# A change to a kernel

A Trainium2 kernel in raw Bass. Each change is traced through the code before it is run; then its result is given, and at the end why.

## The inputs

From the reference program:

~~~python
D_MODEL = 1024
BATCH = 1
SEQ = 4096
DEPTH = 1
CHUNK = 64
D_MIX = D_MODEL
D_SSM = D_MIX // 2
SSM_GROUP = 16
SSM_GROUPS = D_SSM // SSM_GROUP
SSM_STATE = 64
D_ATTN = D_MIX - D_SSM
HEAD_DIM = 64
N_Q_HEADS = D_ATTN // HEAD_DIM
N_KV_HEADS = 2
Q_PER_KV = N_Q_HEADS // N_KV_HEADS
WINDOW = 128
WINDOW_CHUNKS = WINDOW // CHUNK
NUM_BUCKETS = 32
MAX_DISTANCE = 128
RMS_EPS = 1e-6
NEG_INF = -1e30
KV_WIDTH = N_KV_HEADS * HEAD_DIM
SPLITS = (D_SSM, 2 * D_SSM, 2 * D_SSM + D_ATTN, 2 * D_SSM + D_ATTN + KV_WIDTH, 2 * D_SSM + D_ATTN + 2 * KV_WIDTH)
D_IN = 2 * D_SSM + D_ATTN + 2 * KV_WIDTH + D_ATTN
kernel_name = "hymba_s5_swa_sink_hybrid"
_drawn_inputs = setup_inputs
def setup_inputs(seed: int = 0) -> dict:
    key = jax.random.key(seed)
    ks = jax.random.split(key, 18)
    f32 = jnp.float32
    nrm = lambda k, shp, sc: jax.random.normal(k, shp, f32) * sc
    x = jax.random.normal(ks[0], (BATCH, SEQ, D_MODEL), f32)
    norm_g = 1.0 + nrm(ks[1], (DEPTH, D_MODEL), 0.02)
    w_in = nrm(ks[2], (DEPTH, D_MODEL, D_IN), D_MODEL ** -0.5)
    ssm_lambda_re = -0.5 + nrm(ks[3], (DEPTH, SSM_GROUPS, SSM_STATE), 0.01)
    ssm_lambda_im = (jnp.pi * jnp.arange(SSM_STATE, dtype=f32))[None, None, :] + nrm(ks[4], (DEPTH, SSM_GROUPS, SSM_STATE), 0.01)
    ssm_log_dt = jax.random.uniform(ks[5], (DEPTH, SSM_GROUPS), f32, math.log(1e-3), math.log(1e-1))
    ssm_b_re = nrm(ks[6], (DEPTH, SSM_GROUPS, SSM_STATE, SSM_GROUP), (2 * SSM_GROUP) ** -0.5)
    ssm_b_im = nrm(ks[7], (DEPTH, SSM_GROUPS, SSM_STATE, SSM_GROUP), (2 * SSM_GROUP) ** -0.5)
    ssm_c_re = nrm(ks[8], (DEPTH, SSM_GROUPS, SSM_GROUP, SSM_STATE), SSM_STATE ** -0.5)
    ssm_c_im = nrm(ks[9], (DEPTH, SSM_GROUPS, SSM_GROUP, SSM_STATE), SSM_STATE ** -0.5)
    ssm_d = nrm(ks[10], (DEPTH, D_SSM), 1.0)
    ssm_glu_w = nrm(ks[11], (DEPTH, D_SSM, D_SSM), D_SSM ** -0.5)
    ssm_glu_b = nrm(ks[12], (DEPTH, D_SSM), 0.01)
    attn_sinks = nrm(ks[13], (DEPTH, N_Q_HEADS), 0.5)
    rel_bias = nrm(ks[14], (NUM_BUCKETS, N_Q_HEADS), 0.1)
    w_out = nrm(ks[15], (DEPTH, D_MIX, D_MODEL), D_MIX ** -0.5)
    final_norm_g = 1.0 + nrm(ks[16], (D_MODEL,), 0.02)
    return {"x": x, "norm_g": norm_g, "w_in": w_in,
            "ssm_lambda_re": ssm_lambda_re, "ssm_lambda_im": ssm_lambda_im, "ssm_log_dt": ssm_log_dt,
            "ssm_b_re": ssm_b_re, "ssm_b_im": ssm_b_im, "ssm_c_re": ssm_c_re, "ssm_c_im": ssm_c_im,
            "ssm_d": ssm_d, "ssm_glu_w": ssm_glu_w, "ssm_glu_b": ssm_glu_b,
            "attn_sinks": attn_sinks, "rel_bias": rel_bias, "w_out": w_out, "final_norm_g": final_norm_g}
def setup_inputs(seed=0):
    import zlib
    import numpy as np
    out = dict(_drawn_inputs(seed))
    spreads = {}
    factors = {'norm_g': 8.0,
     'ssm_lambda_re': 64.0,
     'ssm_lambda_im': 32.072,
     'ssm_log_dt': 33.352,
     'ssm_b_re': 45.496,
     'ssm_b_im': 45.56,
     'ssm_c_re': 45.312,
     'ssm_c_im': 45.736,
     'ssm_glu_b': 64.0,
     'attn_sinks': 8.0,
     'rel_bias': 8.0,
     'final_norm_g': 8.198}
    for name, (base, spread) in spreads.items():
        noise = np.random.default_rng([zlib.crc32(name.encode()), seed]).standard_normal(out[name].shape)
        drawn = base * np.exp(spread * noise) if base else spread * noise
        out[name] = __import__('jax').numpy.asarray(drawn.astype(out[name].dtype))
    for name, factor in factors.items():
        out[name] = (out[name] * factor).astype(out[name].dtype)
    return out
~~~

## The kernel

This version passes the check below. Parts that the changes do not touch are left out, as marked.

~~~python
import math
from contextlib import ExitStack
import numpy as np
import concourse.bass as bass
from concourse import mybir
F32 = mybir.dt.float32
F16 = mybir.dt.float16
I32 = mybir.dt.int32
ALU = mybir.AluOpType
ACT = mybir.ActivationFunctionType
AX = mybir.AxisListType.X
ABSMAX = bass.bass_isa.ReduceOp.absmax
ds = bass.ds
P = 128
SEQ, D = 4096, 1024
KT = D // P
D_SSM, GROUP, STATE = 512, 16, 64
GROUPS = D_SSM // GROUP
HEADS, HD = 8, 64
CHUNK = 64
BUCKETS, MAX_DISTANCE = 32, 128
EPS = 1e-6
NEG_INF = -1e30
D_IN = 2304
U0, GS0, Q0, K0, V0, GA0 = 0, 512, 1024, 1536, 1664, 1792
STEP = P // GROUP
NCH = SEQ // STEP
LINE = 192
# ... lines 29 to 42 left out
class Chain:
    def __init__(self, eng, sem, base=0):
        self.eng, self.sem, self.base, self.n = eng, sem, base, 0
    def link(self, ins):
        self.n += 1
        ins.then_inc(self.sem, 1)
        self.eng.wait_ge(self.sem, self.base + self.n)
class Layer:
# ... lines 51 to 53 left out
        self.ws = d("ws", [GROUPS, P, 5 * P])
        self.lines = d("lines", [HEADS, CHUNK, LINE])
        self.u_rows = d("u_rows", [SEQ, D_SSM])
        self.q_t = d("q_t", [P, SEQ // CHUNK, 4, CHUNK])
        self.k_t = d("k_t", [P, CHUNK + SEQ])
        self.v_rows = d("v_rows", [CHUNK + SEQ, P])
        self.gs_t = d("gs_t", [4, P, SEQ])
        self.ga_t = d("ga_t", [4, P, SEQ])
        self.y_t = d("y_t", [D_SSM, STEP, NCH])
    def sb(self, ctx, name, shape, dt=F32):
        return ctx.enter_context(self.nc.sbuf_tensor(f"{self.stage}_{name}", shape, dt))
    def ps(self, ctx, name, shape, dt=F32):
        return ctx.enter_context(self.nc.psum_tensor(f"{self.stage}_{name}", shape, dt))
    def sem(self, ctx, *names):
        got = [ctx.enter_context(self.nc.semaphore(f"{self.stage}_{n}")) for n in names]
        return got if len(got) > 1 else got[0]
    def build(self):
        self.stage = "all"
        with ExitStack() as ctx:
            self.ident = self.sb(ctx, "ident", [P, P])
            self.theta_hi = self.sb(ctx, "theta_hi", [P, GROUPS])
            self.theta_lo = self.sb(ctx, "theta_lo", [P, GROUPS])
            self.rho = self.sb(ctx, "rho", [P, GROUPS])
            self.bias_all = self.sb(ctx, "bias_all", [P, 2, 4, P])
# ... lines 78 to 120 stand in the diff
            ct_done, c_ready, pw_ready, g_ready, ca_ready, bb_ready, wt_done, w_copied, w_swapped, k_done, k_copied = \
# ... lines 122 to 131 stand in the diff
                def load(dst, src, sem=loaded):
                    sp.dma_start(dst, src).then_inc(sem, 16)
                    n_loads[0] += 1
                with nc.allow_non_contiguous_dma(reason="small transposed parameters"):
                    for half in (slice(0, H2), slice(H2, P)):
# ... lines 137 to 140 left out
                    load(b0[0:H2], re)
                    load(b0[H2:P], im)
                    load(b0s[0:H2], im)
                    load(b0s[H2:P], re)
                    load(skip[:, :], i["ssm_d"][0].rearrange("(g h) -> h g", h=GROUP))
                    cre, cim = (i[n][0].rearrange("(a g) h p -> (g h) a p", a=4) for n in ("ssm_c_re", "ssm_c_im"))
# ... lines 147 to 152 stand in the diff
                sp.wait_ge(w2_ready, 1)
                sp.dma_start(self.ws[:, :, 4 * P:5 * P].rearrange("g p c -> p g c"),
                             w2[:, :, :, :].rearrange("p g l h -> p g (l h)")).then_inc(stored, 16)
                sp.wait_ge(kpad_ready, 1)
                for j in range(STEP):
# ... lines 158 to 168 stand in the diff
                nc.scalar.activation(s("dt"), s("ldt"), ACT.Exp).then_inc(dt_ready, 1)
                act.wait_ge(arg_ready, 1)
                nc.scalar.activation(s("mag"), s("decay"), ACT.Exp).then_inc(decay_ready, 1)
                act.wait_ge(reduced, 1)
                nc.scalar.activation(s("sin"), s("ang"), ACT.Sin)
# ... lines 174 to 180 stand in the diff
                tt = lambda o, a, b, op: c.link(nc.vector.tensor_tensor(o, a, b, op))
                ts = lambda o, a, x, y, op0, op1: c.link(nc.vector.tensor_scalar(o, a, x, y, op0, op1))
# ... lines 183 to 192 stand in the diff
                tt(s("phi"), s("lim"), s("dt"), M)
                nc.vector.tensor_scalar(s("turns"), s("phi"), 1.0 / TWO_PI, None, M).then_inc(arg_ready, 1)
                v.wait_ge(arg_ready, 1)
                ts(s("whole"), s("turns"), ROUND, ROUND, A, S)
                stt(s("ang"), s("whole"), -C1, s("phi"), M, A)
                stt(s("ang"), s("whole"), -C2, s("ang"), M, A)
                stt(s("ang"), s("whole"), -C3, s("ang"), M, A)
                nc.vector.tensor_scalar(s("ang"), s("ang"), 3.1415925, -3.1415925, ALU.min, ALU.max).then_inc(reduced, 1)
                v.wait_ge(reduced, 1)
# ... lines 202 to 238 left out
                nc.vector.tensor_tensor(pw[:, STEP, 1], s("a"), s("b"), A).then_inc(pw_ready, 1)
# ... lines 240 to 243 left out
                nc.vector.tensor_tensor(bb[:, :, :], bb[:, :, :], tv[:, :, :], A).then_inc(bb_ready, 1)
# ... lines 245 to 248 left out
                for j in range(STEP):
# ... lines 250 to 252 left out
                    if j < STEP - 1:
                        tt(g_in[:, :, j, :], g_in[:, :, j, :], tv[:, :, :], A)
                nc.vector.tensor_tensor(g_in[:, :, j, :], g_in[:, :, j, :], tv[:, :, :], A).then_inc(g_ready, 1)
                for l in range(STEP + 1):
                    tt(ca[:, :, l, :], c1[:, :, :], over_h(pw[:, l, 0]), M)
                    tt(tv[:, :, :], c2[:, :, :], over_h(pw[:, l, 1]), M)
                    if l < STEP:
# ... lines 260 to 281 stand in the diff
                nc.gpsimd.memset(self.ident[:, :], 0.0).then_inc(ident_set, 1)
                g.wait_ge(ident_set, 1)
                nc.gpsimd.affine_select(out=self.ident[:, :], in_=self.ident[:, :], compare_op=ALU.not_equal, fill=1.0,
                                        base=0, pattern=[[-1, P]], channel_multiplier=1).then_inc(ident_ready, 1)
                g.wait_ge(pw_ready, 1)
                for t in range(STEP):
                    c.link(nc.gpsimd.tensor_tensor(w2[:, :, t, :], c2[:, :, :], over_h(pw[:, t + 1, 0]), ALU.mult))
                    c.link(nc.gpsimd.tensor_tensor(tp[:, :, :], c1[:, :, :], over_h(pw[:, t + 1, 1]), ALU.mult))
# ... lines 290 to 295 stand in the diff
                pe.wait_ge(c_loaded, 64)
                for v in range(2):
# ... lines 298 to 303 stand in the diff
                        pe.wait_ge(w_swapped, q - 1)
                    for a in range(4):
                        last = nc.tensor.transpose(in_ps[:, q % 2, a, :],
                                                   g_in[:, 4 * q + a].rearrange("p j h -> p (j h)"), self.ident[:, :])
                    last.then_inc(wt_done, 1)
                pe.wait_ge(ca_ready, 1)
                for q in range(GROUPS // 4):
                    if q >= 2:
                        pe.wait_ge(k_copied, q - 1)
                    for a in range(4):
                        g = 4 * q + a
# ... lines 315 to 441 stand in the diff
        ACCS = 3
        seen = {"d": 0, "a": 0}
        nth = []
        for e, _, _ in order:
            nth.append(seen[e])
            seen[e] += 1
        per = {"d": ND, "a": NA}
        with ExitStack() as ctx:
# ... lines 450 to 457 left out
            stage = {e: self.sb(ctx, f"stage_{e}", [P, 2, BLK]) for e in "da"}
# ... lines 459 to 461 left out
            squares, mean_ready, rstd_ready, xs_ready, t_done, hi_ready, lo_ready, acc_done = self.sem(
                ctx, "squares", "mean_ready", "rstd_ready", "xs_ready", "t_done", "hi_ready", "lo_ready", "acc_done")
            moved = {e: self.sem(ctx, f"moved_{e}") for e in "da"}
            stored = {e: [self.sem(ctx, f"stored_{e}{n}") for n in range(2)] for e in "da"}
            x_rows = i["x"][0].rearrange("(t p) d -> t p d", p=P)
            def load_x(sp, T, par):
                sp.wait_ge(xs_ready, T + 1)
                sp.dma_start(x_in[:, par, :], x_rows[ds(T, 1)].rearrange("a p d -> p (a d)")).then_inc(x_loaded[par], 16)
# ... lines 470 to 472 left out
            def dve_mean(v, T, par):
                v.wait_ge(squares, T + 1)
                nc.vector.tensor_scalar(stat[:, par, 1:2], stat[:, par, 0:1], 1.0 / D / X_SCALE ** 2, EPS / X_SCALE ** 2,
                                        ALU.mult, ALU.add).then_inc(mean_ready, 1)
# ... lines 477 to 483 left out
            def pe_transposes(pe, T, par):
                pe.wait_ge(xs_ready, T + 3)
                pe.wait_ge(lo_ready, T + 1)
                for k in range(KT):
                    last = nc.tensor.transpose(t_ps[:, par, k, :], xs[:, par, k * P:(k + 1) * P], self.ident[:, :])
                last.then_inc(t_done, 1)
            def act_hi(act, T, par, t, bp):
                act.wait_ge(t_done, T + 3)
                nc.scalar.copy(x_hi[:, bp, :, t * P:(t + 1) * P], t_ps[:, par]).then_inc(hi_ready, 1)
            def dve_lo(v, T, par, t, bp):
                v.wait_ge(hi_ready, T + 1)
                nc.vector.tensor_tensor(x_lo[:, bp, :, t * P:(t + 1) * P], t_ps[:, par], x_hi[:, bp, :, t * P:(t + 1) * P],
                                        ALU.subtract).then_inc(lo_ready, 1)
# ... lines 497 to 506 left out
            def _(sp):
                sp.sem_inc(q_stored, 16)
                for e in "da":
                    for n in range(2):
                        sp.sem_inc(stored[e][n], 16)
                def body(b, bp, more):
                    pos = b * BLK
                    for n, (e, kind, col) in enumerate(order):
                        if more and n % 4 == 0 and n < 16:
                            load_x(sp, (b + 1) * TILES + n // 4, n // 4 % 2)
                        if kind == "q" and col < Q - 1:
# ... lines 518 to 524 stand in the diff
                            continue
                        if kind == "k":
                            dst = self.k_t[:, ds(pos + CHUNK, BLK)]
                        elif kind == "u":
                            dst = self.u_rows[ds(pos + col * P, P), :]
                        elif kind == "v":
# ... lines 531 to 537 stand in the diff
                for n in range(2):
                    sp.wait_ge(stored["d"][n], 16 + 16 * NB * (ND - Q) // 2)
                    sp.wait_ge(stored["a"][n], 16 + 16 * NB * NA // 2)
            @block.scalar
            def _(act):
# ... lines 543 to 546 left out
                def body(b, bp, more):
                    for n, (e, kind, col) in enumerate(order):
                        if e == "a":
                            act.wait_ge(acc_done, len(order) * b + n + 1)
                            act.wait_ge(stored["a"][nth[n] % 2], 16 * (b * (NA // 2) + nth[n] // 2 + 1))
                            nc.scalar.activation(stage["a"][:, nth[n] % 2, :], acc[:, n % ACCS, :], ACT.Silu,
                                                 scale=self.unscale[:, 0:1]).then_inc(moved["a"], 1)
# ... lines 554 to 562 left out
            def _(v):
                v.sem_inc(moved["d"], ND)
                v.sem_inc(lo_ready, 2)
# ... lines 566 to 568 left out
                def body(b, bp, more):
                    for n, (e, kind, col) in enumerate(order):
                        if e == "d":
# ... lines 572 to 578 left out
                            else:
                                v.wait_ge(stored["d"][nth[n] % 2], 16 * (b * ((ND - Q) // 2) + (nth[n] - Q) // 2 + 1))
                                nc.vector.tensor_scalar(stage["d"][:, nth[n] % 2, :], acc[:, n % ACCS, :],
                                                        self.unscale[:, 0:1], None, ALU.mult).then_inc(moved["d"], 1)
# ... lines 583 to 591 left out
            def _(g):
                g.sem_inc(xs_ready, 2)
                def body(b, bp, more):
                    if more:
                        for t in range(TILES):
                            pool_scale(g, (b + 1) * TILES + t, t % 2)
                blocks(g, lambda T: pool_scale(g, T, T % 2), body)
            @block.tensor
            def _(pe):
                pe.sem_inc(t_done, 2)
                def body(b, bp, more):
                    pe.wait_ge(lo_ready, TILES * (b + 1) + 2)
                    for n, (e, kind, col) in enumerate(order):
                        p = n - ACCS
                        if p >= 0:
                            pe.wait_ge(moved[order[p][0]], per[order[p][0]] * (b + 1) + nth[p] + 1)
                        else:
                            p += len(order)
                            pe.wait_ge(moved[order[p][0]], per[order[p][0]] * b + nth[p] + 1)
                        out = acc[:, n % ACCS, :]
                        parts = ((x_hi, self.w_hi), (x_hi, self.w_lo), (x_lo, self.w_hi))
                        steps = [(k, x, w) for k in range(KT) for x, w in parts]
                        if kind == "v":
# ... lines 615 to 627 stand in the diff
                            pe_transposes(pe, (b + 1) * TILES + n // 4, n // 4 % 2)
                blocks(pe, lambda T: pe_transposes(pe, T, T % 2), body)
    def attention(self):
        nc, i, self.stage = self.nc, self.i, "attention"
        PAIRS = SEQ // P
        with ExitStack() as ctx:
# ... lines 634 to 665 left out
            def _(sp):
                def step(n, slot, at):
                    if has(at, 0):
                        if has(at, 4):
                            sp.wait_ge(scored, n - 3)
                        pos, sem = n * P, qk_loaded[slot]
# ... lines 672 to 675 left out
                    if has(at, 2):
# ... lines 677 to 679 left out
                        pos, sem = (n - 2) * P, vg_loaded[o]
# ... lines 681 to 686 left out
            def _(pe):
                def step(n, slot, at):
                    par = slot % 2
                    if has(at, 0):
# ... lines 691 to 693 left out
                        for kv in range(2):
                            rows = slice(64 * kv, 64 * kv + 64)
                            for e in range(2):
                                for pair in range(2):
                                    c = (2 * e + pair) * P
                                    last = nc.tensor.matmul(s_ps[:, par, kv, c:c + P],
# ... lines 700 to 781 left out
            def _(g):
                def step(n, slot, at):
                    if has(at, 1):
                        before = (slot + 3) % 4
                        g.wait_ge(inv_ready, n)
                        nc.gpsimd.tensor_tensor(s[:, before], s[:, before],
                                                m[:, before, 0, :].unsqueeze(2).to_broadcast([P, 8, P]), ALU.mult).then_inc(normed, 1)
                pipeline(g, step)
    def ssm_scan(self):
        nc, i, self.stage = self.nc, self.i, "ssm_scan"
        BLKS = NCH // P
# ... lines 793 to 796 left out
                rows = self.sb(tctx, "rows", [P, 2, STEP * D_SSM])
# ... lines 798 to 805 left out
                def _(sp):
                    for b in range(BLKS):
                        if b >= 2:
                            sp.wait_ge(grouped_a, b - 1)
                            sp.wait_ge(grouped_d, b - 1)
                        sp.dma_start(rows[:, b % 2, :], src[b]).then_inc(rows_in[b % 2], 16)
                @block.gpsimd
                def _(g):
                    nc.gpsimd.iota(kk[:, :], pattern=[[1, NCH]], base=0, channel_multiplier=0,
                                   allow_small_or_imprecise_dtypes=True).then_inc(counted, 1)
                    g.wait_ge(counted, 1)
# ... lines 817 to 851 left out
                def _(act):
                    mover(act, 0, nc.scalar.copy, moved_a, grouped_a)
                @block.vector
                def _(v):
                    mover(v, 1, nc.vector.tensor_copy, moved_d, grouped_d)
# ... lines 857 to 888 left out
            def _(sp):
                def step(n, slot, at):
                    if has(at, 0):
                        if has(at, 4):
                            sp.wait_ge(y_done, n - 3)
                        sp.dma_start(w[:, slot], self.ws[ds(n, 1)].rearrange("a p (v c) -> p (a v) c", v=5)).then_inc(w_in[slot], 16)
                    if has(at, 3):
                        sp.wait_ge(y_moved, n - 2)
                        o = (slot + 1) % 2
                        for t in range(STEP):
                            sp.dma_start(y_dst[ds(n - 3, 1), t].rearrange("a h k -> h (a k)"),
                                         ys[t * GROUP:(t + 1) * GROUP, o, :]).then_inc(y_out[o], 16)
                pipeline(sp, step)
                for n in range(2):
                    sp.wait_ge(y_out[n], 16 * STEP * GROUPS // 2)
# ... lines 904 to 992 left out
            def _(g):
                for par in range(2):
                    nc.gpsimd.memset(pc[:, par, 0:1], 0.0).then_inc(zeroed, 1)
                    nc.gpsimd.memset(psn[:, par, 0:1], 0.0).then_inc(zeroed, 1)
                g.wait_ge(zeroed, 4)
                def step(n, slot, at):
                    o = (slot + 1) % 2
                    if has(at, 1):
                        g.wait_ge(scanned, n)
                        if has(at, 3):
                            g.wait_ge(y_done, n - 2)
                        nc.gpsimd.tensor_tensor(pc[:, o, 1:], z[:, o, :], cos[:, o, :], ALU.mult)
                        nc.gpsimd.tensor_tensor(psn[:, o, 1:], z[:, o, :], sin[:, o, :], ALU.mult).then_inc(spread, 1)
                pipeline(g, step)
    def out_projection(self):
        nc, i, self.stage = self.nc, self.i, "out_projection"
        BLK = 512
# ... lines 1010 to 1175 left out
            def _(g):
                def step(n, par, at):
                    if has(at, 0):
                        if has(at, 2):
                            g.wait_ge(out_done, 4 * (n - 1))
                        nc.gpsimd.tensor_copy(cat[:, par, 4:8, :], self.y_attn[:, :, ds(n * BLK, BLK)]).then_inc(attn_copied, 1)
                    if has(at, 1):
                        for t in range(4):
                            g.wait_ge(mean_ready, (n - 1) * 4 + t + 1)
                            nc.gpsimd.tensor_tensor(stat[:, t % 2, 2:3], stat[:, t % 2, 1:2], self.minus_half[:, :],
                                                    ALU.pow).then_inc(rstd_ready, 1)
                pipeline(g, step)
_INS = ["x", "norm_g", "w_in", "ssm_lambda_re", "ssm_lambda_im", "ssm_log_dt", "ssm_b_re", "ssm_b_im", "ssm_c_re",
        "ssm_c_im", "ssm_d", "ssm_glu_w", "ssm_glu_b", "attn_sinks", "rel_bias", "w_out", "final_norm_g"]
def kernel(**inputs):
# ... lines 1191 to 1196 left out
    for name, a in given.items():
        arrays[f"in_{name}"] = a
        ins[name] = nc.dram_tensor(f"in_{name}", a.shape, mybir.dt.from_np(a.dtype), kind="ExternalInput").ap()
# ... lines 1200 to 1203 left out
~~~

## The check

Each version is built for the chip and then run in the instruction-level simulator with its race detector on. The run must end, and the outputs must be finite and agree with the reference within bounds. A version can fail by a data race, a semaphore race, a deadlock, NaN or inf, wrong values, a read of memory that it has not written, or a refusal by the build. The simulator fills memory that was never written with NaN and refuses most reads of bytes that still belong to an earlier tile.

## Change 1, to the kernel above

~~~diff
--- before.py
+++ after.py
@@ -78,43 +78,56 @@
             self.bias_first = self.sb(ctx, "bias_first", [P, 2, 4, P])
             self.sink = self.sb(ctx, "sink", [P, 8])
             self.minus_half = self.sb(ctx, "minus_half", [P, 1])
-            self.ssm_parameters()
-            self.bias_tables()
             with ExitStack() as wctx:
-                self.w_hi = self.sb(wctx, "w_hi", [P, KT, D_IN], F16)
-                self.w_lo = self.sb(wctx, "w_lo", [P, KT, D_IN], F16)
+                self.w_parts = self.sb(wctx, "w_parts", [P, KT + 2, D_IN])
+                parts = self.w_parts[:, :, :].bitcast(F16)
+                self.w_hi, self.w_lo = parts[:, :, 0:D_IN], parts[:, :, D_IN:]
                 self.unscale = self.sb(wctx, "unscale", [P, 2])
-                self.split_w_in()
+                self.preparation()
                 self.in_projection()
             self.y_attn = self.sb(ctx, "y_attn", [P, 4, SEQ])
             self.attention()
             self.ssm_scan()
             self.out_projection()
-    def ssm_parameters(self):
-        nc, i, self.stage = self.nc, self.i, "ssm_parameters"
+    def preparation(self):
+        nc, i, self.stage = self.nc, self.i, "preparation"
         with ExitStack() as ctx:
             sb = lambda n, s: self.sb(ctx, n, s)
             H2 = P // 2
-            small = sb("small", [P, 32, GROUPS])
-            row = {}
+            spare = self.w_parts[:, 0:2, :].rearrange("p a m -> p (a m)")
+            wide = [P, GROUPS, GROUP]
+            WIDE = GROUPS * GROUP
+            row, taken = {}, [0]
+            def in_spare(n):
+                taken[0] += n
+                return spare[:, taken[0] - n:taken[0]]
+            small = in_spare(32 * GROUPS).rearrange("p (n g) -> p n g", g=GROUPS)
+            c_nat = in_spare(8 * P).rearrange("p (v a c) -> p v a c", v=2, a=4)
+            b0, b0s, tv, tp = (in_spare(WIDE).rearrange("p (g h) -> p g h", h=GROUP) for _ in range(4))
             def s(name):
                 return small[:, row.setdefault(name, len(row)), :]
             pw = sb("pw", [P, STEP + 1, 2, GROUPS])
-            b0, b0s = sb("b0", [P, GROUPS, GROUP]), sb("b0s", [P, GROUPS, GROUP])
-            bb, bbs = sb("bb", [P, GROUPS, GROUP]), sb("bbs", [P, GROUPS, GROUP])
-            c_nat = sb("c_nat", [P, 2, 4, P])
-            c1, c2 = sb("c1", [P, GROUPS, GROUP]), sb("c2", [P, GROUPS, GROUP])
-            tv, tp = sb("tv", [P, GROUPS, GROUP]), sb("tp", [P, GROUPS, GROUP])
+            bb, bbs = sb("bb", wide), sb("bbs", wide)
+            c1, c2 = sb("c1", wide), sb("c2", wide)
             g_in = sb("g_in", [P, GROUPS, STEP, GROUP])
             ca = sb("ca", [P, GROUPS, STEP + 1, GROUP])
             w2 = sb("w2", [P, GROUPS, STEP, GROUP])
-            w_in = sb("w_in_ssm", [P, GROUPS, 2, P])
+            w_in = sb("w_in_ssm", [P, 2, 4, 2, P])
             kpad = sb("kpad", [GROUP, GROUPS, (2 * STEP - 1) * GROUP])
             skip = sb("skip", [GROUP, GROUPS])
             skip_eye = sb("skip_eye", [GROUP, GROUPS, GROUP])
+            table = sb("table", [BUCKETS, HEADS])
+            hot = sb("hot", [BUCKETS, LINE])
+            line = sb("line", [HEADS, LINE])
+            zeros = sb("zeros", [P, P])
+            gain = sb("gain", [P, KT])
+            most = sb("most", [P, KT])
+            gain_scaled = sb("gain_scaled", [P, KT])
+            top = sb("top", [P, 4])
             ct_ps = self.ps(ctx, "ct_ps", [P, 2, 4, P])
             in_ps = self.ps(ctx, "in_ps", [P, 2, 4, P])
             k_ps = self.ps(ctx, "k_ps", [P, 2, 4, P])
+            line_ps = self.ps(ctx, "line_ps", [P, 512])
             loaded, c_loaded, ident_set, ident_ready, dt_ready, decay_ready, reduced, trig_ready, dve, pool = self.sem(
                 ctx, "loaded", "c_loaded", "ident_set", "ident_ready", "dt_ready", "decay_ready", "reduced",
                 "trig_ready", "dve", "pool")
@@ -122,10 +135,23 @@
                 self.sem(ctx, "ct_done", "c_ready", "pw_ready", "g_ready", "ca_ready", "bb_ready", "wt_done", "w_copied",
                          "w_swapped", "k_done", "k_copied")
             kpad_ready, w2_ready, stored, arg_ready = self.sem(ctx, "kpad_ready", "w2_ready", "stored", "arg_ready")
+            w_stored = [self.sem(ctx, f"w_stored{n}") for n in range(2)]
+            bias_loaded, line_done, line_ready, lines_out, bias_in, bias_ready, zeroed, padded, masked = self.sem(
+                ctx, "bias_loaded", "line_done", "line_ready", "lines_out", "bias_in", "bias_ready", "zeroed", "padded",
+                "masked")
+            g_loaded, most_ready, gained, top_ready, all_ready, scale_ready, hi_ready, lo_ready = self.sem(
+                ctx, "g_loaded", "most_ready", "gained", "top_ready", "all_ready", "scale_ready", "hi_ready", "lo_ready")
+            w_loaded = [self.sem(ctx, f"w_loaded{k}") for k in range(KT)]
+            w_rows = i["w_in"][0].rearrange("(k p) m -> k p m", p=P)
             n_loads = [0]
-            wide = [P, GROUPS, GROUP]
             def over_h(x):
                 return x.unsqueeze(2).to_broadcast(wide)
+            def column_parts():
+                same = lambda a, b: (lambda x: x[:, a:b],) * 2
+                def heads(a):
+                    return (lambda x: x[:, a:a + 512].rearrange("p (v r d) -> p r v d", v=2, r=4),
+                            lambda x: x[:, a:a + 512].rearrange("p (r v d) -> p r v d", v=2, r=4))
+                return same(U0, Q0), heads(Q0), same(K0, GA0), heads(GA0)
             block = ctx.enter_context(nc.Block())
             @block.sync
             def _(sp):
@@ -147,6 +173,36 @@
                     for v, (x, y) in enumerate(((cre, cim), (cim, cre))):
                         sp.dma_start(c_nat[:, v, :, 0:H2], x).then_inc(c_loaded, 16)
                         sp.dma_start(c_nat[:, v, :, H2:P], y).then_inc(c_loaded, 16)
+                    sp.dma_start(gain[:, :], i["norm_g"][0].rearrange("(k p) -> p k", p=P)).then_inc(g_loaded, 16)
+                sp.dma_start(table[:, :], i["rel_bias"]).then_inc(bias_loaded, 16)
+                sp.dma_start(hot[:, :], i["one_hot"]).then_inc(bias_loaded, 16)
+                for k in range(KT):
+                    sp.dma_start(self.w_parts[:, k + 2, :], w_rows[k]).then_inc(w_loaded[k], 16)
+                sink = i["attn_sinks"][0].rearrange("(k p r) -> r k p", k=2, p=2)
+                with nc.allow_non_contiguous_dma(reason="sinks, one by one"):
+                    for r in range(2):
+                        for e in range(2):
+                            for k in range(2):
+                                sp.dma_start(self.sink[64 * r:64 * r + 64, 4 * k + 2 * e:4 * k + 2 * e + 2],
+                                             sink[r, k].partition_broadcast(64)).then_inc(padded, 16)
+                sp.wait_ge(zeroed, 1)
+                sp.dma_start(self.k_t[:, 0:CHUNK], zeros[:, 0:CHUNK]).then_inc(padded, 16)
+                sp.dma_start(self.v_rows[0:CHUNK, :], zeros[0:CHUNK, :]).then_inc(padded, 16)
+                sp.wait_ge(line_ready, 1)
+                sp.dma_start(self.lines, line[:, :].unsqueeze(1).to_broadcast([HEADS, CHUNK, LINE])).then_inc(lines_out, 16)
+                sp.wait_ge(lines_out, 16)
+                for kv in range(2):
+                    for r in range(2):
+                        rows = slice(64 * r, 64 * r + 64)
+                        for e, c0, key, n in ((1, 0, 0, P), (0, 0, 64, 64), (0, 64, 0, 64)):
+                            src = bass.AP(self.lines.tensor, self.lines.offset + (kv * 4 + r) * CHUNK * LINE + 63 + key,
+                                          [[LINE - 1, 64], [2 * CHUNK * LINE, 2], [1, n]])
+                            sp.dma_start(self.bias_all[rows, kv, 2 * e:2 * e + 2, c0:c0 + n], src).then_inc(bias_in, 16)
+                for q in range(GROUPS // 4):
+                    sp.wait_ge(w_copied, q + 1)
+                    sp.wait_ge(w_swapped, q + 1)
+                    sp.dma_start(self.ws[4 * q:4 * q + 4, :, 0:2 * P].rearrange("g p c -> p g c"),
+                                 w_in[:, q % 2].rearrange("p g v c -> p g (v c)")).then_inc(w_stored[q % 2], 16)
                 sp.wait_ge(ca_ready, 1)
                 sp.dma_start(self.ws[:, :, 3 * P:4 * P].rearrange("g p c -> p g c"),
                              ca[:, :, 1:, :].rearrange("p g l h -> p g (l h)")).then_inc(stored, 16)
@@ -158,11 +214,10 @@
                     lo = (STEP - 1 - j) * GROUP
                     sp.dma_start(self.ws[:, j * GROUP:(j + 1) * GROUP, 2 * P:3 * P].rearrange("g h c -> h g c"),
                                  kpad[:, :, lo:lo + P]).then_inc(stored, 16)
-                sp.wait_ge(w_copied, GROUPS // 4)
-                sp.wait_ge(w_swapped, GROUPS // 4)
-                sp.dma_start(self.ws[:, :, 0:2 * P].rearrange("g p c -> p g c"),
-                             w_in[:, :, :, :].rearrange("p g v c -> p g (v c)")).then_inc(stored, 16)
-                sp.wait_ge(stored, 16 * (STEP + 3))
+                sp.wait_ge(stored, 16 * (STEP + 2))
+                for n in range(2):
+                    sp.wait_ge(w_stored[n], 16 * GROUPS // 8)
+                sp.wait_ge(padded, 16 * (8 + 2))
             @block.scalar
             def _(act):
                 act.wait_ge(loaded, 16 * n_loads[0])
@@ -174,7 +229,18 @@
                 nc.scalar.activation(s("sin_half"), s("ang"), ACT.Sin, scale=0.5).then_inc(trig_ready, 1)
                 for q in range(GROUPS // 4):
                     act.wait_ge(wt_done, q + 1)
-                    nc.scalar.copy(w_in[:, 4 * q:4 * q + 4, 0, :], in_ps[:, q % 2]).then_inc(w_copied, 1)
+                    if q >= 2:
+                        act.wait_ge(w_stored[q % 2], 16 * (q // 2))
+                    nc.scalar.copy(w_in[:, q % 2, :, 0, :], in_ps[:, q % 2]).then_inc(w_copied, 1)
+                act.wait_ge(w2_ready, 1)
+                act.wait_ge(scale_ready, 1)
+                for k in range(KT):
+                    if k >= 2:
+                        act.wait_ge(lo_ready, k - 1)
+                    for frm, to in column_parts():
+                        last = nc.scalar.activation(to(self.w_hi[:, k, :]), frm(self.w_parts[:, k + 2, :]), ACT.Identity,
+                                                    scale=gain_scaled[:, k:k + 1])
+                    last.then_inc(hi_ready, 1)
             @block.vector
             def _(v):
                 c = Chain(v, dve)
@@ -183,10 +249,15 @@
                 stt = lambda o, a, x, b, op0, op1: c.link(nc.vector.scalar_tensor_tensor(
                     out=o, in0=a, scalar=x, in1=b, op0=op0, op1=op1))
                 M, A, S = ALU.mult, ALU.add, ALU.subtract
+                nc.vector.memset(self.minus_half[:, :], -0.5)
+                nc.vector.memset(zeros[:, :], 0.0).then_inc(zeroed, 1)
+                c.link(nc.vector.memset(kpad[:, :, 0:(STEP - 1) * GROUP], 0.0))
                 v.wait_ge(ct_done, 1)
                 for half, sign in ((slice(0, H2), 1.0), (slice(H2, P), -1.0)):
                     ts(c1[half].rearrange("p (a g) h -> p a (g h)", a=4), ct_ps[half, 0], sign, None, M, ALU.bypass)
                 ts(c2[:, :, :].rearrange("p (a g) h -> p a (g h)", a=4), ct_ps[:, 1], -1.0, None, M, ALU.bypass)
+                v.wait_ge(line_done, 1)
+                nc.vector.tensor_copy(line[:, :], line_ps[0:HEADS, 0:LINE]).then_inc(line_ready, 1)
                 v.wait_ge(loaded, 16 * n_loads[0])
                 v.wait_ge(dt_ready, 1)
                 tt(s("decay"), s("lre"), s("dt"), M)
@@ -260,22 +331,51 @@
                         tt(ca[:, :, l, :], ca[:, :, l, :], tv[:, :, :], A)
                 nc.vector.tensor_tensor(ca[:, :, l, :], ca[:, :, l, :], tv[:, :, :], A).then_inc(ca_ready, 1)
                 for q in range(GROUPS // 4):
+                    v.wait_ge(w_loaded[q], 16)
+                    nc.vector.tensor_reduce(most[:, q:q + 1], self.w_parts[:, q + 2, :], AX, ALU.max,
+                                            apply_absolute_value=True).then_inc(most_ready, 1)
                     v.wait_ge(wt_done, q + 1)
                     v.wait_ge(w_copied, q + 1)
-                    nc.vector.tensor_copy(w_in[:, 4 * q:4 * q + 4, 1, 0:H2], in_ps[:, q % 2, :, H2:P])
-                    nc.vector.tensor_scalar(w_in[:, 4 * q:4 * q + 4, 1, H2:P], in_ps[:, q % 2, :, 0:H2], -1.0, None,
+                    nc.vector.tensor_copy(w_in[:, q % 2, :, 1, 0:H2], in_ps[:, q % 2, :, H2:P])
+                    nc.vector.tensor_scalar(w_in[:, q % 2, :, 1, H2:P], in_ps[:, q % 2, :, 0:H2], -1.0, None,
                                             M).then_inc(w_swapped, 1)
-                c.link(nc.vector.memset(kpad[:, :, 0:(STEP - 1) * GROUP], 0.0))
+                    v.wait_ge(k_done, q + 1)
+                    nc.vector.tensor_copy(kpad[:, 4 * q:4 * q + 4, (STEP - 1) * GROUP:],
+                                          k_ps[0:GROUP, q % 2]).then_inc(k_copied, 1)
+                v.wait_ge(g_loaded, 16)
+                v.wait_ge(most_ready, KT)
+                nc.vector.tensor_tensor(most[:, :], most[:, :], gain[:, :], M).then_inc(gained, 1)
+                v.wait_ge(gained, 1)
+                nc.vector.tensor_reduce(top[:, 0:1], most[:, :], AX, ALU.max, apply_absolute_value=True).then_inc(top_ready, 1)
                 v.wait_ge(ident_ready, 1)
                 tt(skip_eye[:, :, :], self.ident[0:GROUP, 0:GROUP].unsqueeze(1).to_broadcast([GROUP, GROUPS, GROUP]),
                    skip[:, :].unsqueeze(2).to_broadcast([GROUP, GROUPS, GROUP]), M)
-                for q in range(GROUPS // 4):
-                    v.wait_ge(k_done, q + 1)
-                    nc.vector.tensor_copy(kpad[:, 4 * q:4 * q + 4, (STEP - 1) * GROUP:],
-                                          k_ps[0:GROUP, q % 2]).then_inc(k_copied, 1)
                 v.wait_ge(k_copied, GROUPS // 4)
                 tap0 = kpad[:, :, (STEP - 1) * GROUP:STEP * GROUP]
                 nc.vector.tensor_tensor(tap0, tap0, skip_eye[:, :, :], A).then_inc(kpad_ready, 1)
+                v.wait_ge(all_ready, 1)
+                ts(top[:, 2:3].bitcast(I32), top[:, 1:2].bitcast(I32), 0x7F800000, None, ALU.bitwise_and, ALU.bypass)
+                ts(top[:, 2:3], top[:, 2:3], 2.0 ** -100, None, ALU.max, ALU.bypass)
+                c.link(nc.vector.reciprocal(top[:, 3:4], top[:, 2:3]))
+                ts(top[:, 3:4], top[:, 3:4], 2.0 ** 14, None, M, ALU.bypass)
+                nc.vector.tensor_scalar(gain_scaled[:, :], gain[:, :], top[:, 3:4], None, M).then_inc(scale_ready, 1)
+                ts(self.unscale[:, 0:1], top[:, 2:3], 2.0 ** -19, None, M, ALU.bypass)
+                ts(self.unscale[:, 1:2], top[:, 2:3], 2.0 ** -22, None, M, ALU.bypass)
+                v.wait_ge(bias_in, 16 * 12)
+                nc.vector.tensor_copy(self.bias_first[:, :, :, :], self.bias_all[:, :, :, :]).then_inc(bias_ready, 1)
+                v.wait_ge(bias_ready, 1)
+                nc.vector.memset(self.bias_first[:, :, 0:2, 64:128], NEG_INF).then_inc(masked, 1)
+                v.wait_ge(masked, 1)
+                for k in range(KT):
+                    v.wait_ge(hi_ready, k + 1)
+                    if k >= 2:
+                        v.wait_ge(lo_ready, k - 1)
+                    for n, (frm, to) in enumerate(column_parts()):
+                        last = nc.vector.scalar_tensor_tensor(out=to(self.w_lo[:, k, :]), in0=frm(self.w_parts[:, k + 2, :]),
+                                                              scalar=gain_scaled[:, k:k + 1], in1=to(self.w_hi[:, k, :]),
+                                                              op0=M, op1=S)
+                    last.then_inc(lo_ready, 1)
+                v.wait_ge(lo_ready, KT)
             @block.gpsimd
             def _(g):
                 c = Chain(g, pool)
@@ -290,6 +390,8 @@
                     if t < STEP - 1:
                         c.link(nc.gpsimd.tensor_tensor(w2[:, :, t, :], w2[:, :, t, :], tp[:, :, :], ALU.subtract))
                 nc.gpsimd.tensor_tensor(w2[:, :, t, :], w2[:, :, t, :], tp[:, :, :], ALU.subtract).then_inc(w2_ready, 1)
+                g.wait_ge(top_ready, 1)
+                nc.gpsimd.partition_all_reduce(top[:, 1:2], top[:, 0:1], P, ABSMAX).then_inc(all_ready, 1)
             @block.tensor
             def _(pe):
                 pe.wait_ge(ident_ready, 1)
@@ -298,6 +400,8 @@
                     for a in range(4):
                         last = nc.tensor.transpose(ct_ps[:, v, a, :], c_nat[:, v, a, :], self.ident[:, :])
                 last.then_inc(ct_done, 1)
+                pe.wait_ge(bias_loaded, 32)
+                nc.tensor.matmul(line_ps[0:HEADS, 0:LINE], table[:, :], hot[:, :], start=True, stop=True).then_inc(line_done, 1)
                 pe.wait_ge(g_ready, 1)
                 for q in range(GROUPS // 4):
                     if q >= 2:
@@ -315,127 +419,15 @@
                         last = nc.tensor.matmul(k_ps[0:GROUP, q % 2, a, :], bb[:, g, :],
                                                 ca[:, g, 0:STEP, :].rearrange("p l h -> p (l h)"), start=True, stop=True)
                     last.then_inc(k_done, 1)
-    def bias_tables(self):
-        nc, i, self.stage = self.nc, self.i, "bias_tables"
-        with ExitStack() as ctx:
-            table = self.sb(ctx, "table", [BUCKETS, HEADS])
-            hot = self.sb(ctx, "hot", [BUCKETS, LINE])
-            line = self.sb(ctx, "line", [HEADS, LINE])
-            zeros = self.sb(ctx, "zeros", [P, P])
-            line_ps = self.ps(ctx, "line_ps", [P, 512])
-            loaded, line_done, line_ready, lines_out, bias_in, bias_ready, zeroed, padded, masked = self.sem(
-                ctx, "loaded", "line_done", "line_ready", "lines_out", "bias_in", "bias_ready", "zeroed", "padded", "masked")
-            block = ctx.enter_context(nc.Block())
-            count = [0]
-            @block.sync
-            def _(sp):
-                sp.dma_start(table[:, :], i["rel_bias"]).then_inc(loaded, 16)
-                sp.dma_start(hot[:, :], i["one_hot"]).then_inc(loaded, 16)
-                sink = i["attn_sinks"][0].rearrange("(k p r) -> r k p", k=2, p=2)
-                with nc.allow_non_contiguous_dma(reason="sinks, one by one"):
-                    for r in range(2):
-                        for e in range(2):
-                            for k in range(2):
-                                sp.dma_start(self.sink[64 * r:64 * r + 64, 4 * k + 2 * e:4 * k + 2 * e + 2],
-                                             sink[r, k].partition_broadcast(64)).then_inc(padded, 16)
-                                count[0] += 16
-                sp.wait_ge(zeroed, 1)
-                sp.dma_start(self.k_t[:, 0:CHUNK], zeros[:, 0:CHUNK]).then_inc(padded, 16)
-                sp.dma_start(self.v_rows[0:CHUNK, :], zeros[0:CHUNK, :]).then_inc(padded, 16)
-                sp.wait_ge(line_ready, 1)
-                sp.dma_start(self.lines, line[:, :].unsqueeze(1).to_broadcast([HEADS, CHUNK, LINE])).then_inc(lines_out, 16)
-                sp.wait_ge(lines_out, 16)
-                for head in range(HEADS):
-                    kv, pair, r = head // 4, head // 2 % 2, head % 2
-                    rows = slice(64 * r, 64 * r + 64)
-                    for e, c0, key in ((1, 0, 0), (1, 64, 64), (0, 0, 64), (0, 64, 0)):
-                        src = bass.AP(self.lines.tensor, self.lines.offset + head * CHUNK * LINE + 63 + key,
-                                      [[LINE - 1, 64], [1, 64]])
-                        sp.dma_start(self.bias_all[rows, kv, 2 * e + pair, c0:c0 + 64], src).then_inc(bias_in, 16)
-                sp.wait_ge(padded, count[0] + 32)
-            @block.tensor
-            def _(pe):
-                pe.wait_ge(loaded, 32)
-                nc.tensor.matmul(line_ps[0:HEADS, 0:LINE], table[:, :], hot[:, :], start=True, stop=True).then_inc(line_done, 1)
-            @block.vector
-            def _(v):
-                nc.vector.memset(self.minus_half[:, :], -0.5)
-                nc.vector.memset(zeros[:, :], 0.0).then_inc(zeroed, 1)
-                v.wait_ge(line_done, 1)
-                nc.vector.tensor_copy(line[:, :], line_ps[0:HEADS, 0:LINE]).then_inc(line_ready, 1)
-                v.wait_ge(bias_in, 16 * 4 * HEADS)
-                nc.vector.tensor_copy(self.bias_first[:, :, :, :], self.bias_all[:, :, :, :]).then_inc(bias_ready, 1)
-                v.wait_ge(bias_ready, 1)
-                nc.vector.memset(self.bias_first[:, :, 0:2, 64:128], NEG_INF).then_inc(masked, 1)
-                v.wait_ge(masked, 1)
-    def split_w_in(self):
-        nc, i, self.stage = self.nc, self.i, "split_w_in"
-        with ExitStack() as ctx:
-            raw = self.sb(ctx, "w_raw", [P, KT, D_IN])
-            gain = self.sb(ctx, "gain", [P, KT])
-            most = self.sb(ctx, "most", [P, KT])
-            top = self.sb(ctx, "top", [P, 4])
-            g_in, gained, reduced, top_ready, all_ready, dve, scale_ready, hi_ready, lo_ready = self.sem(
-                ctx, "g_in", "gained", "reduced", "top_ready", "all_ready", "dve", "scale_ready", "hi_ready", "lo_ready")
-            w_in_sem = [self.sem(ctx, f"w_loaded{k}") for k in range(KT)]
-            w = i["w_in"][0].rearrange("(k p) m -> p k m", p=P)
-            plain = ((4 * P, K0, P), (5 * P, GS0, 4 * P), (13 * P, U0, 4 * P), (17 * P, V0, P))
-            block = ctx.enter_context(nc.Block())
-            @block.sync
-            def _(sp):
-                with nc.allow_non_contiguous_dma(reason="one column of gains"):
-                    sp.dma_start(gain[:, :], i["norm_g"][0].rearrange("(k p) -> p k", p=P)).then_inc(g_in, 16)
-                for k in range(KT):
-                    for to, frm, n in plain:
-                        sp.dma_start(raw[:, k, to:to + n], w[:, k, frm:frm + n]).then_inc(w_in_sem[k], 16)
-                    for to, frm in ((0, Q0), (9 * P, GA0)):
-                        for kv in range(2):
-                            dst = raw[:, k, to:to + 4 * P].rearrange("p (r v d) -> p v r d", r=4, v=2)
-                            sp.dma_start(dst[:, kv], w[:, k, frm + kv * 256:frm + kv * 256 + 256].rearrange(
-                                "p (r d) -> p r d", r=4)).then_inc(w_in_sem[k], 16)
-            @block.vector
-            def _(v):
-                c = Chain(v, dve)
-                v.wait_ge(g_in, 16)
-                for k in range(KT):
-                    v.wait_ge(w_in_sem[k], 8 * 16)
-                    nc.vector.tensor_scalar(raw[:, k, :], raw[:, k, :], gain[:, k:k + 1], None, ALU.mult).then_inc(gained, 1)
-                    v.wait_ge(gained, k + 1)
-                    nc.vector.tensor_reduce(most[:, k:k + 1], raw[:, k, :], AX, ALU.max,
-                                            apply_absolute_value=True).then_inc(reduced, 1)
-                v.wait_ge(reduced, KT)
-                nc.vector.tensor_reduce(top[:, 0:1], most[:, :], AX, ALU.max).then_inc(top_ready, 1)
-                v.wait_ge(all_ready, 1)
-                c.link(nc.vector.tensor_scalar(top[:, 2:3].bitcast(I32), top[:, 1:2].bitcast(I32), 0x7F800000, None,
-                                               ALU.bitwise_and))
-                c.link(nc.vector.tensor_scalar(top[:, 2:3], top[:, 2:3], 2.0 ** -100, None, ALU.max))
-                c.link(nc.vector.reciprocal(top[:, 3:4], top[:, 2:3]))
-                c.link(nc.vector.tensor_scalar(self.unscale[:, 0:1], top[:, 2:3], 2.0 ** -19, None, ALU.mult))
-                c.link(nc.vector.tensor_scalar(self.unscale[:, 1:2], top[:, 2:3], 2.0 ** -22, None, ALU.mult))
-                nc.vector.tensor_scalar(top[:, 3:4], top[:, 3:4], 2.0 ** 14, None, ALU.mult).then_inc(scale_ready, 1)
-                v.wait_ge(scale_ready, 1)
-                for k in range(KT):
-                    v.wait_ge(hi_ready, k + 1)
-                    nc.vector.scalar_tensor_tensor(out=self.w_lo[:, k, :], in0=raw[:, k, :], scalar=top[:, 3:4],
-                                                   in1=self.w_hi[:, k, :], op0=ALU.mult, op1=ALU.subtract).then_inc(lo_ready, 1)
-                v.wait_ge(lo_ready, KT)
-            @block.gpsimd
-            def _(g):
-                g.wait_ge(top_ready, 1)
-                nc.gpsimd.partition_all_reduce(top[:, 1:2], top[:, 0:1], P, ABSMAX).then_inc(all_ready, 1)
-            @block.scalar
-            def _(act):
-                act.wait_ge(scale_ready, 1)
-                for k in range(KT):
-                    nc.scalar.activation(self.w_hi[:, k, :], raw[:, k, :], ACT.Identity, scale=top[:, 3:4]).then_inc(hi_ready, 1)
     def in_projection(self):
         nc, i, self.stage = self.nc, self.i, "in_projection"
         BLK, TILES = 512, 4
         NB = SEQ // BLK
         X_SCALE = 32.0
-        order = [("d", "q", 0), ("a", "gs", 5), ("d", "q", 1), ("a", "gs", 6), ("d", "q", 2), ("a", "gs", 7),
-                 ("d", "q", 3), ("a", "gs", 8), ("d", "k", 4), ("a", "ga", 9), ("d", "u", 0), ("a", "ga", 10),
-                 ("d", "u", 1), ("a", "ga", 11), ("d", "u", 2), ("a", "ga", 12), ("d", "u", 3), ("d", "v", 0)]
+        order = [("d", "q", 0), ("a", "gs", 0), ("d", "q", 1), ("a", "gs", 1), ("d", "q", 2), ("a", "gs", 2),
+                 ("d", "q", 3), ("a", "gs", 3), ("d", "k", 0), ("a", "ga", 0), ("d", "u", 0), ("a", "ga", 1),
+                 ("d", "u", 1), ("a", "ga", 2), ("d", "u", 2), ("a", "ga", 3), ("d", "u", 3), ("d", "v", 0)]
+        first_column = {"gs": GS0, "q": Q0, "k": K0, "ga": GA0}
         Q = 4
         ND = sum(e == "d" for e, _, _ in order)
         NA = len(order) - ND
@@ -518,7 +510,6 @@
                             continue
                         sp.wait_ge(moved[e], per[e] * (b + 1) + nth[n] + 1)
                         src = stage[e][:, nth[n] % 2, :]
-                        r = {"gs": col - 5, "ga": col - 9}.get(kind)
                         if kind == "q":
                             sp.dma_start(self.q_t[:, ds(b * (BLK // CHUNK), BLK // CHUNK)],
                                          q_stage[:, :, :, :]).then_inc(q_stored, 16)
@@ -531,7 +522,7 @@
                             dst = self.v_rows[ds(pos + CHUNK, BLK), :].rearrange("(t p) d -> p t d", p=P)
                             src = src.rearrange("p (t d) -> p t d", t=TILES)
                         else:
-                            dst = {"gs": self.gs_t, "ga": self.ga_t}[kind][r, :, ds(pos, BLK)]
+                            dst = {"gs": self.gs_t, "ga": self.ga_t}[kind][col, :, ds(pos, BLK)]
                         sp.dma_start(dst, src).then_inc(stored[e][nth[n] % 2], 16)
                 blocks(sp, lambda T: load_x(sp, T, T % 2), body)
                 sp.wait_ge(q_stored, 16 + 16 * NB)
@@ -615,13 +606,14 @@
                             for t in range(TILES):
                                 for m, (k, x, w) in enumerate(steps):
                                     last = nc.tensor.matmul(out[:, t * P:(t + 1) * P], x[:, bp, k, t * P:(t + 1) * P],
-                                                            w[:, k, 17 * P:18 * P], start=m == 0, stop=m == len(steps) - 1)
+                                                            w[:, k, V0:V0 + P], start=m == 0, stop=m == len(steps) - 1)
                         else:
                             for m, (k, x, w) in enumerate(steps):
                                 if kind == "u":
-                                    lhs, rhs = x[:, bp, k, col * P:(col + 1) * P], w[:, k, 13 * P:17 * P]
+                                    lhs, rhs = x[:, bp, k, col * P:(col + 1) * P], w[:, k, U0:U0 + 512]
                                 else:
-                                    lhs, rhs = w[:, k, col * P:(col + 1) * P], x[:, bp, k, :]
+                                    c0 = first_column[kind] + col * P
+                                    lhs, rhs = w[:, k, c0:c0 + P], x[:, bp, k, :]
                                 last = nc.tensor.matmul(out, lhs, rhs, start=m == 0, stop=m == len(steps) - 1)
                         last.then_inc(acc_done, 1)
                         if more and n % 4 == 3 and n < 16:
~~~

### Trace

1. The diff, hunk by hunk.
 - build: one `w_parts` [P, 10, 2304] F32. `w_hi` and `w_lo` are its F16 halves, and `preparation` replaces three stages.
 - Buffers: `small`, `c_nat`, `b0`, `b0s`, `tv`, `tp` move into rows 0 and 1 of `w_parts`. `w_in` shrinks to two slots of four groups. Bias and gain tiles and `line_ps` join.
 - Semaphores: `w_stored[2]`, the bias set, the gain set, `w_loaded[8]`; `column_parts` is new.
 - SP: loads of gain, table, hot, eight w rows and sinks; zero pads, lines, bias tables; a per-q store of `w_in`.
 - ACT: a `w_stored` wait from q=2, then the hi split.
 - DVE: memsets and the line copy early; the q loop now holds the |w| maximum, the swap and the `k_ps` copy; then top, scale, unscale, bias_first, lo split.
 - Pool: the all-reduce at its end. PE: the line matmul after `ct_done`.
 - in_projection: natural column offsets in place of permuted ones.

2. Spare size. 32·32 + 8·128 + 4·512 = 1024 + 1024 + 2048 = 4096 elements, against 2·2304 = 4608. It fits, and the raw rows load into rows 2 to 9, so the two do not touch.

3. SBUF bytes during preparation. Persistent: 512 + 384 + 8192 + 32 + 4 = 9124; `w_parts` 92160; `unscale` 8. Stage: pw 2304, four wide 8192, g_in 16384, ca 18432, w2 16384, w_in 8192, kpad 30720, skip 128, skip_eye 2048, table 32, hot 768, line 768, zeros 512, gain group 112, which is 104976. The total is 206268. The Trainium skill's SBUF page gives about 208 KiB usable, 212992 bytes, so about 6.7 KB is left. PSUM: 2 + 2 + 2 + 1 = 7 banks of 8.

4. Does the in-place split overwrite a raw row still needed? Step k reads row k+2 and writes row k, which held raw k-2. At k=2 ACT waits `lo_ready` ≥ 1, so lo 0 has finished, and lo 0 itself waited for hi 0. At k=7 the wait is 6, covering lo 5 on row 7. DVE has the same wait plus `hi_ready` ≥ k+1. Rows 0 and 1: ACT waits `w2_ready` (Pool's last read of `tp`) and `scale_ready` (behind all DVE uses of `small` and `tv`). `c_nat` was last read before `ct_done`, on which DVE waited. No overlap remains.

5. Are the `w_in` slots reused safely? q=2 writes slot 0: ACT waits `w_stored[0]` ≥ 16. q=7: `w_stored[1]` ≥ 48, stores q=1, 3, 5. DVE's swap follows `w_copied` ≥ q+1, so it inherits that wait. Each slot semaphore has one store in flight at a time.

6. The q loop on DVE now reads, in order: `v.wait_ge(w_loaded[q], 16)`, reduce, `v.wait_ge(wt_done, q + 1)`, `v.wait_ge(w_copied, q + 1)`, swap with `.then_inc(w_swapped, 1)`, then `v.wait_ge(k_done, q + 1)` and the copy with `k_copied`. Formerly all eight swaps came first and the `k_done` waits stood in a later loop. Can PE deliver `k_done` that early?

7. PE's order, from printed lines. After `g_ready` comes `for q in range(GROUPS // 4)` with `pe.wait_ge(w_swapped, q - 1)` from q=2, four transposes, and `last.then_inc(wt_done, 1)`. Only after this loop, at the outer indentation, come `pe.wait_ge(ca_ready, 1)` and the second q loop, whose matmuls increment `k_done`. The diff leaves both loops as they were, so all eight transpose groups precede the first `k_done`.

8. By hand:
 - PE q=0, 1: no wait, so `wt_done` = 2.
 - ACT copies q=0, 1, so `w_copied` = 2.
 - DVE q=0: `w_loaded[0]` is met by a DMA that waits for nothing; swap gives `w_swapped` = 1. It then waits `k_done` ≥ 1.
 - PE q=2: needs `w_swapped` ≥ 1, met; `wt_done` = 3.
 - PE q=3: needs `w_swapped` ≥ 2. The second increment is DVE's q=1 swap, which stands after the q=0 wait for `k_done` ≥ 1.
 - `k_done` = 1 needs PE past q=3 to q=7.

9. Could anything break this cycle? `w_swapped` is incremented only in that DVE loop and `k_done` only in PE's second loop. The Trainium skill says TensorE may pull LDWEIGHTS ahead, but MATMULs stay in program order, so no later matmul can pass q=3's wait. Hence PE and DVE wait on each other at every timing.

10. What hangs behind it: ACT q=2 needs `w_stored[0]` ≥ 16, which the q=0 store gives, so it copies; at q=3 it waits for `wt_done` ≥ 4. SP issues the q=0 store and stops at `w_swapped` ≥ 2. Pool finishes `w2` and stops at `top_ready`.

11. Could another fault come before the hang? The line matmul uses its own bank, with `bias_loaded` ≥ 32 counting exactly two DMAs. DVE copies it after `line_done`, and SP's `line_ready` and `zeroed` waits are met early. Twelve bias DMAs (2·2·3) match 16·12. The `kpad` memset covers columns below 112 and is chained. The head views are a partition plus three free dims, and the activation scale is a [P, 1] SBUF column. `unscale` has its own tile. No earlier break appears.

12. The in_projection offsets: q column r of `w_hi` holds heads (r, v=0), (r, v=1), as the removed loads did; u, gs, k and v read at their natural offsets. They agree, though the run does not get there.

13. Weighing: the split in place and the slot reuse close. The cycle of step 8 is certain on every schedule, with DVE at `k_done` ≥ 1 and PE at `w_swapped` ≥ 2. The forecast is a deadlock in preparation.

Verdict before the run: it deadlocks (chance of passing: 2 in 100).

### Result

The version was refused by the build.

~~~text
AssertionError: scalar_tensor_tensor: in0 lowers to [[23040, 128], [64, 4], [256, 2], [1, 64]], which has 3 free dimensions of more than one element; the compiler back end takes at most two besides the partition dimension (contiguous dimensions merge: slice or rearrange the operand so that they do, or issue one scalar_tensor_tensor per outer index) (the compiler back end: "ScalarTensorTensor instruction requires 2D or 3D inputs")
  line 1193, in kernel: Layer(nc, ins, out).build()
  line 86, in build: self.preparation()
  line 244, in preparation: @block.vector
  line 374, in _: last = nc.vector.scalar_tensor_tensor(out=to(self.w_lo[:, k, :]), in0=frm(self.w_parts[:, k + 2, :]),
~~~

## Trying a fix

The message refuses `in0` of the low-part `scalar_tensor_tensor` on DVE. `frm` from `heads` turns 512 columns from (v r d) into r, v, d: after the partition pair [23040, 128] stand [64, 4], [256, 2], [1, 64], and none of the three merges. The build takes two free dimensions. The change set this off by moving the head permutation out of the removed loads into `column_parts`. A repair must permute with two free dimensions on every operand. Splitting `heads` by v does so for both `heads(Q0)` and `heads(GA0)`, and for ACT's matching views: the source is [64, 4], [1, 64], the target [128, 4], [1, 64]. Behind the refusal, the wait cycle of steps 7 to 9 stays, so the `k_done` waits need their own loop after the eight swaps.

~~~diff
--- before.py
+++ after.py
@@ -149,8 +149,8 @@
             def column_parts():
                 same = lambda a, b: (lambda x: x[:, a:b],) * 2
-                def heads(a):
-                    return (lambda x: x[:, a:a + 512].rearrange("p (v r d) -> p r v d", v=2, r=4),
-                            lambda x: x[:, a:a + 512].rearrange("p (r v d) -> p r v d", v=2, r=4))
-                return same(U0, Q0), heads(Q0), same(K0, GA0), heads(GA0)
+                def heads(a, v):
+                    return (lambda x: x[:, a + 256 * v:a + 256 * v + 256].rearrange("p (r d) -> p r d", r=4),
+                            lambda x: x[:, a:a + 512].rearrange("p (r v d) -> p v r d", v=2, r=4)[:, v])
+                return same(U0, Q0), heads(Q0, 0), heads(Q0, 1), same(K0, GA0), heads(GA0, 0), heads(GA0, 1)
             block = ctx.enter_context(nc.Block())
             @block.sync
@@ -340,4 +340,5 @@
                     nc.vector.tensor_scalar(w_in[:, q % 2, :, 1, H2:P], in_ps[:, q % 2, :, 0:H2], -1.0, None,
                                             M).then_inc(w_swapped, 1)
+                for q in range(GROUPS // 4):
                     v.wait_ge(k_done, q + 1)
                     nc.vector.tensor_copy(kpad[:, 4 * q:4 * q + 4, (STEP - 1) * GROUP:],
~~~

Each head part now has two free dimensions, and the six parts still cover all 2304 columns once. `hi_ready` and `lo_ready` still rise once per k, on the last part, so no count changes. DVE now finishes all swaps before it waits for `k_done`, so PE leaves its transpose loop. No space is added. What remains is risk in code that the build had not yet reached or the run had not executed, mainly the split in place and the strided F16 weights. Chance of passing: 84 in 100.

The patched version passed the check.

The run confirms the two edits together; it tested neither alone, and the patched version was not run on a chip. The patch cures the refusal and gives up the `k_ps` copy inside the q loop. PE's k matmuls could instead join its transpose loop. Not "two free dimensions on every operand": at most two are needed, and each new source view merges into one run of 256.

## Why change 1 failed

The message gives the rule: `scalar_tensor_tensor` takes at most two free dimensions of more than one element, counted after contiguous ones merge. Before the change its `in0` was `raw[:, k, :]`, one run, because DMAs had permuted the heads.

The deadlock that the trace foresaw has its own rule: on one engine, a wait must not stand before an increment that the producer of the awaited count needs first. All swaps formerly preceded the `k_done` waits.

On a chip. The build refuses this version, so no program exists and nothing reaches a chip.

The trace in hindsight. Step 11 went wrong. It noted that "The head views are a partition plus three free dims" and passed on to the activation scale, concluding "No earlier break appears". Legality was assumed for every instruction that uses the views, and the operands of `scalar_tensor_tensor` were not written out.

Step 13 therefore forecast the wrong failure, since a build refusal precedes any wait. The cycle of steps 6 to 9 follows from the printed lines, but no run shows it: the failing version was refused before it ran, and the patched version no longer has it. The byte sums of step 3, the waits of steps 4 and 5 and the offsets of step 12 recount correctly.

To carry over. When a layout permutation moves from DMA into the operand views of a compute instruction, write out each view's steps and counts, merge what is contiguous, and compare the remaining free dimensions with the limit of that instruction; here `scalar_tensor_tensor` takes two, while the same source views raised nothing in the `activation`.
